# A change to a kernel

A Trainium2 kernel in Tile for eight cores. Each change is traced through the code before it is run; then its result is given, and at the end why.

## The reference

~~~python
import jax
import jax.numpy as jnp
from jax import lax
import numpy as np
D_MODEL = 1024
BATCH = 1
SEQ = 512
DEPTH = 1
CHUNK = 64
EPS = 1e-6
NEG_INF = -1e30
CONV_CH = 512
CONV_K = 31
N_Q_HEADS = 8
N_KV_HEADS = 2
HEAD_DIM = 64
Q_GROUP = N_Q_HEADS // N_KV_HEADS
ATTN_WIDTH = N_Q_HEADS * HEAD_DIM
KV_WIDTH = N_KV_HEADS * HEAD_DIM
WINDOW = 128
WINDOW_CHUNKS = WINDOW // CHUNK
BAND = WINDOW_CHUNKS * CHUNK
N_BRANCH = 2
OFF_CONV = 0
OFF_Q = OFF_CONV + 2 * CONV_CH
OFF_K = OFF_Q + ATTN_WIDTH
OFF_V = OFF_K + KV_WIDTH
OFF_GATE = OFF_V + KV_WIDTH
IN_COLS = OFF_GATE + N_BRANCH * D_MODEL
PEER_HEADS = 8
PEER_NKEYS = 128
PEER_N = PEER_NKEYS * PEER_NKEYS
PEER_QDIM = 256
PEER_HALF = PEER_QDIM // 2
PEER_TOPK = 16
PEER_BLOCK = 128
N_MOD = 6
kernel_name = "hybrid_conv_swa_peer_block"
def rms_norm(x, g):
    x32 = x.astype(jnp.float32)
    y = x32 * lax.rsqrt(jnp.mean(x32 * x32, axis=-1, keepdims=True) + EPS)
    return (y * g.astype(jnp.float32)).astype(x.dtype)
def layer_norm(x, g, b):
    x32 = x.astype(jnp.float32)
    mu = jnp.mean(x32, axis=-1, keepdims=True)
    var = jnp.mean(jnp.square(x32 - mu), axis=-1, keepdims=True)
    y = (x32 - mu) * lax.rsqrt(var + EPS)
    return (y * g.astype(jnp.float32) + b.astype(jnp.float32)).astype(x.dtype)
def alibi_slopes(n):
    return jnp.asarray(2.0 ** (-8.0 * np.arange(1, n + 1) / n), dtype=jnp.float32)
def conformer_conv(a, w_dw, b_dw, ln_g, ln_b, w_pw):
    u = a[..., :CONV_CH] * jax.nn.sigmoid(a[..., CONV_CH:])
    y = lax.conv_general_dilated(
        u, w_dw[:, None, :].astype(u.dtype), window_strides=(1,),
        padding=[(CONV_K - 1, 0)],
        dimension_numbers=("NWC", "WIO", "NWC"), feature_group_count=CONV_CH)
    y = layer_norm(y + b_dw, ln_g, ln_b)
    return jax.nn.silu(y) @ w_pw
def _band(t):
    n_chunks = t.shape[1]
    tp = jnp.pad(t, ((0, 0), (WINDOW_CHUNKS - 1, 0), (0, 0), (0, 0), (0, 0)))
    return jnp.concatenate([tp[:, w:w + n_chunks] for w in range(WINDOW_CHUNKS)], axis=2)
def window_attention(q, k, v, sinks):
    b, s, _ = q.shape
    n_chunks = s // CHUNK
    q = q.reshape(b, n_chunks, CHUNK, N_KV_HEADS, Q_GROUP, HEAD_DIM) * (HEAD_DIM ** -0.5)
    kb = _band(k.reshape(b, n_chunks, CHUNK, N_KV_HEADS, HEAD_DIM))
    vb = _band(v.reshape(b, n_chunks, CHUNK, N_KV_HEADS, HEAD_DIM))
    scores = jnp.einsum("bcqkgd,bcjkd->bkgcqj", q, kb).astype(jnp.float32)
    qi = jnp.arange(CHUNK)[:, None]
    j = jnp.arange(BAND)[None, :]
    dist = jnp.abs(qi + (WINDOW_CHUNKS - 1) * CHUNK - j).astype(jnp.float32)
    valid = (jnp.arange(n_chunks)[:, None] + j // CHUNK - (WINDOW_CHUNKS - 1)) >= 0
    slopes = alibi_slopes(N_Q_HEADS).reshape(N_KV_HEADS, Q_GROUP)
    scores = scores - slopes[:, :, None, None, None] * dist
    scores = jnp.where(valid[:, None, :], scores, NEG_INF)
    sink = sinks.astype(jnp.float32).reshape(N_KV_HEADS, Q_GROUP)[None, :, :, None, None, None]
    m = jnp.maximum(jnp.max(scores, axis=-1, keepdims=True), sink)
    p = jnp.exp(scores - m)
    p = p / (jnp.sum(p, axis=-1, keepdims=True) + jnp.exp(sink - m))
    o = jnp.einsum("bkgcqj,bcjkd->bcqkgd", p.astype(vb.dtype), vb)
    return o.reshape(b, s, ATTN_WIDTH)
def peer(xn, w_pq, sub_keys, u, v):
    b, s, d = xn.shape
    t = b * s
    xf = xn.reshape(t, d)
    q = (xf @ w_pq).reshape(t, PEER_HEADS, 2, PEER_HALF)
    sc = jnp.einsum("thpd,hpnd->thpn", q, sub_keys).astype(jnp.float32)
    vals, idx = lax.top_k(sc, PEER_TOPK)
    cand = (vals[:, :, 0, :, None] + vals[:, :, 1, None, :]).reshape(t, PEER_HEADS, PEER_TOPK * PEER_TOPK)
    cidx = (idx[:, :, 0, :, None] * PEER_NKEYS + idx[:, :, 1, None, :]).reshape(t, PEER_HEADS, PEER_TOPK * PEER_TOPK)
    best, pos = lax.top_k(cand, PEER_TOPK)
    eidx = jnp.take_along_axis(cidx, pos, axis=-1)
    g = jax.nn.softmax(best, axis=-1).astype(xn.dtype)
    n_blk = t // PEER_BLOCK
    eidx = eidx.reshape(n_blk, PEER_BLOCK, PEER_HEADS * PEER_TOPK)
    g = g.reshape(n_blk, PEER_BLOCK, PEER_HEADS * PEER_TOPK)
    xb = xf.reshape(n_blk, PEER_BLOCK, d)
    def block(args):
        xt, it, gt = args
        ue = jnp.take(u, it, axis=0)
        act = jax.nn.gelu(jnp.einsum("td,tkd->tk", xt, ue), approximate=False) * gt
        ve = jnp.take(v, it, axis=0)
        return jnp.einsum("tk,tkd->td", act, ve)
    out = lax.map(block, (xb, eidx, g))
    return out.reshape(b, s, d)
def setup_float32(seed: int = 0) -> dict:
    key = jax.random.key(0)
    ks = jax.random.split(key, 24)
    f32 = jnp.float32
    nrm = lambda k, shape, sc: jax.random.normal(k, shape, f32) * sc
    return {
        "x": nrm(ks[0], (BATCH, SEQ, D_MODEL), 1.0),
        "c": nrm(ks[1], (BATCH, D_MODEL), 1.0),
        "w_ada": nrm(ks[2], (DEPTH, D_MODEL, N_MOD * D_MODEL), D_MODEL ** -0.5),
        "b_ada": nrm(ks[3], (DEPTH, N_MOD * D_MODEL), 0.02),
        "g_norm1": 1.0 + nrm(ks[4], (DEPTH, D_MODEL), 0.02),
        "w_in": nrm(ks[5], (DEPTH, D_MODEL, IN_COLS), D_MODEL ** -0.5),
        "w_dw": nrm(ks[6], (DEPTH, CONV_K, CONV_CH), CONV_K ** -0.5),
        "b_dw": nrm(ks[7], (DEPTH, CONV_CH), 0.02),
        "ln_g": 1.0 + nrm(ks[8], (DEPTH, CONV_CH), 0.02),
        "ln_b": nrm(ks[9], (DEPTH, CONV_CH), 0.02),
        "w_conv_out": nrm(ks[10], (DEPTH, CONV_CH, D_MODEL), CONV_CH ** -0.5),
        "w_attn_out": nrm(ks[11], (DEPTH, ATTN_WIDTH, D_MODEL), ATTN_WIDTH ** -0.5),
        "attn_sinks": nrm(ks[12], (DEPTH, N_Q_HEADS), 0.5),
        "w_out": nrm(ks[13], (DEPTH, D_MODEL, D_MODEL), D_MODEL ** -0.5),
        "g_norm2": 1.0 + nrm(ks[14], (DEPTH, D_MODEL), 0.02),
        "w_pq": nrm(ks[15], (DEPTH, D_MODEL, PEER_HEADS * PEER_QDIM), D_MODEL ** -0.5),
        "sub_keys": nrm(ks[16], (DEPTH, PEER_HEADS, 2, PEER_NKEYS, PEER_HALF), PEER_HALF ** -0.5),
        "peer_u": nrm(ks[17], (DEPTH, PEER_N, D_MODEL), D_MODEL ** -0.5),
        "peer_v": nrm(ks[18], (DEPTH, PEER_N, D_MODEL), PEER_TOPK ** -0.5),
        "g_final": 1.0 + nrm(ks[19], (D_MODEL,), 0.02),
    }
def reference_float32(x, c, w_ada, b_ada, g_norm1, w_in, w_dw, b_dw, ln_g, ln_b, w_conv_out, w_attn_out,
              attn_sinks, w_out, g_norm2, w_pq, sub_keys, peer_u, peer_v, g_final):
    cond = jax.nn.silu(c)
    h = x
    for l in range(DEPTH):
        mod = (cond @ w_ada[l] + b_ada[l])[:, None, :]
        shift1, scale1, gate1, shift2, scale2, gate2 = jnp.split(mod, N_MOD, axis=-1)
        n1 = rms_norm(h, g_norm1[l]) * (1 + scale1) + shift1
        z = n1 @ w_in[l]
        branch_a = conformer_conv(z[..., OFF_CONV:OFF_Q], w_dw[l], b_dw[l], ln_g[l], ln_b[l], w_conv_out[l])
        attn = window_attention(z[..., OFF_Q:OFF_K], z[..., OFF_K:OFF_V], z[..., OFF_V:OFF_GATE], attn_sinks[l])
        branch_b = attn @ w_attn_out[l]
        gates = jax.nn.sigmoid(z[..., OFF_GATE:])
        merged = gates[..., :D_MODEL] * branch_a + gates[..., D_MODEL:] * branch_b
        h = h + gate1 * (merged @ w_out[l])
        n2 = rms_norm(h, g_norm2[l]) * (1 + scale2) + shift2
        h = h + gate2 * peer(n2, w_pq[l], sub_keys[l], peer_u[l], peer_v[l])
    return rms_norm(h, g_final)
_drawn_inputs = setup_float32
def setup_float32(seed=0):
    import zlib
    import numpy as np
    out = dict(_drawn_inputs(seed))
    spreads = {}
    factors = {'b_ada': 2.745,
     'g_norm1': 5.462,
     'b_dw': 6.081,
     'ln_g': 27.589,
     'ln_b': 27.118,
     'attn_sinks': 8.0,
     'g_norm2': 16.569,
     'g_final': 7.839}
    for name, (base, spread) in spreads.items():
        noise = np.random.default_rng([zlib.crc32(name.encode()), seed]).standard_normal(out[name].shape)
        drawn = base * np.exp(spread * noise) if base else spread * noise
        out[name] = jnp.asarray(drawn.astype(out[name].dtype))
    for name, factor in factors.items():
        out[name] = (out[name] * factor).astype(out[name].dtype)
    return out
def setup_inputs():
    return {k: jnp.asarray(v).astype(jnp.bfloat16) for k, v in setup_float32(0).items()}
def reference(**inputs):
    out = reference_float32(**{k: v.astype(jnp.float32) for k, v in inputs.items()})
    return jax.tree.map(lambda v: v.astype(jnp.bfloat16), out)
~~~

## The kernel

This version passes the check below. Parts that the changes do not touch are left out, as marked.

~~~python
import numpy as np
import concourse.bass as bass
from concourse import mybir
BF = mybir.dt.bfloat16
F32 = mybir.dt.float32
I32 = mybir.dt.int32
ALU = mybir.AluOpType
ACT = mybir.ActivationFunctionType
AX = mybir.AxisListType
GROUPS = [list(range(8))]
CORES = ("core_a", "core_b", "hbm")
EPS = 1e-6
def input_shard_spec():
    return {
        "w_dw": (None, None, CORES),
        "b_dw": (None, CORES),
        "attn_sinks": (None, CORES),
        "w_pq": (None, None, CORES),
        "peer_u": (None, CORES, None),
        "peer_v": (None, CORES, None),
    }
def _core_table():
    q = np.arange(64)[:, None]
    j = np.arange(128)[None, :]
    dist = np.abs(q + 64 - j).astype(np.float32)
    out = np.zeros((8, 128, 256), np.float32)
    for h in range(8):
        b = -(2.0 ** (-(h + 1))) * dist
        first = b.copy()
        first[:, :64] = -1e30
        out[h, :64, 0:128], out[h, 64:, 0:128] = first, b
        out[h, :64, 128:256], out[h, 64:, 128:256] = b, b
    return out
def _parity_table():
    out = np.zeros((8, 128, 3), np.float32)
    for h in range(8):
        out[h, :, h % 2] = 1.0
    out[:, :64, 2], out[:, 64:, 2] = 1.0, 0.5
    return out
def kernel(tc, ins, outs):
    nc = tc.nc
    pid = nc.partition_id()
    V, S, T, P, SY = nc.vector, nc.scalar, nc.tensor, nc.gpsimd, nc.sync
# ... lines 44 to 46 left out
    with ExitStack() as st:
        sb = st.enter_context(tc.sbuf_pool(name="sb", bufs=1))
        ps = st.enter_context(tc.psum_pool(name="ps", bufs=1))
        cur = [sb]
        def tl(shape, dt, name, tag=None, bufs=None, pool=None):
            kw = {}
            if tag:
                kw["tag"] = tag
            if bufs:
                kw["bufs"] = bufs
            return (pool or cur[0]).tile(shape, dt, name=name, **kw)
        def mmt(name, shape=(128, 512), dt=F32):
            return ps.tile(list(shape), dt, name=name, tag="mm", bufs=2)
        def hht(name, shape=(128, 512), dt=F32):
            return ps.tile(list(shape), dt, name=name, tag="hh", bufs=3)
        def trt(name, shape=(128, 1024), dt=BF):
            return ps.tile(list(shape), dt, name=name, tag="tr", bufs=2)
        def smt(name, shape, dt=F32):
            return ps.tile(list(shape), dt, name=name, tag="sm", bufs=1)
        def bc(ap, shape):
            return ap.broadcast_to(shape)
        def rsqrt(name, xx, shape, steps=2, fill=lambda: None):
            yy = tl(shape, I32, name + "_y", tag="rq_y" + str(shape[1]))
            V.tensor_scalar(yy[:], xx.bitcast(I32), -0.5, float(0x5F3759DF), ALU.mult, ALU.add)
            yf = yy[:].bitcast(F32)
            uu = tl(shape, F32, name + "_u", tag="rq_u" + str(shape[1]))
            for _ in range(steps):
                fill()
                V.scalar_tensor_tensor(uu[:], yf, -0.5, yf, ALU.mult, ALU.mult)
                fill()
                V.tensor_tensor(uu[:], uu[:], xx, ALU.mult)
                fill()
                V.scalar_tensor_tensor(yf, uu[:], 1.5, yf, ALU.add, ALU.mult)
            return yf
        def after(inst, *befores):
            for b in befores:
                tc.add_manual_dep(inst.ins, b.ins.name,
                                  mybir.DependencyInfo(mybir.DependencyClass.Sync, mybir.DependencyReason.DATA),
                                  reason="load order")
            return inst
        bulk = []
        def load(out, in_, depth=4):
            d = SY.dma_start(out=out, in_=in_)
            if len(bulk) >= depth:
                after(d, bulk[-depth])
            bulk.append(d)
            return d
        def exchange(dst, src, pat, kind):
            with tc.collective(replica_groups=GROUPS, shared_outs=[dst], sems=1) as cc:
                inc = cc.remote_dma_broadcast_einops(dst, src, remote_sem=cc.sems[0], **{kind: pat})
                cc.wait_inc(cc.sems[0], inc, acquire=[dst])
        def alltoall(dst, src):
            exchange(dst, src, "R p S f -> S p R f", "rearrange")
        def allgather(dst, src):
            return exchange(dst, src, "R p f -> S p R f", "repeat")
        wco = tl([128, 2, 4, 1024], BF, "wco", tag="L0")
        wout = tl([128, 8, 1024], BF, "wout", tag="L1")
        ust = [tl([128, 8, 1024], BF, "ust%d" % i, tag="L%d" % (2 + i)) for i in range(2)]
        wpq = tl([128, 8, 256], BF, "wpq")
        uT = tl([128, 8, 2048], BF, "uT")
        n2a = tl([128, 8, 8, 64], BF, "n2a")
        vca = tl([128, 14], F32, "vca")
        vec = tl([128, 24], F32, "vec")
        lnv = tl([128, 9], F32, "lnv")
        mod1 = tl([128, 8, 2], F32, "mod1")
        mod2 = tl([128, 8, 4], F32, "mod2")
        G2 = tl([128, 8], F32, "G2")
        ga1h = tl([128, 8], F32, "ga1h")
        xoT = tl([128, 8, 64], F32, "xoT")
        kT16 = tl([128, 16, 128], BF, "kT16")
        ryy = tl([128, 8, 64], BF, "ryy")
        ryo = tl([128, 8, 64], BF, "ryo")
        rg = tl([128, 8, 128], BF, "rg")
        tab = tl([128, 256], F32, "tab")
        ptab = tl([128, 3], F32, "ptab")
        iota8 = tl([128, 128, 8], BF, "iota8")
        ident = tl([128, 128], BF, "ident")
        on512 = tl([128, 128], BF, "on512")
        on1024 = tl([128, 128], BF, "on1024")
        eps1 = tl([1, 128], BF, "eps1")
        ones1 = tl([1, 128], BF, "ones1")
        iota_i = tl([128, 128], I32, "iota_i")
        iota_b = tl([128, 128], BF, "iota_b")
        iota16 = tl([128, 16, 16], BF, "iota16")
        SEG = [(0, 1, 16), (1, 1, 8), (2, 2, 5), (4, 4, 3), (8, 8, 1)]
        NS = sum(n * m for _, n, m in SEG)
        pos_i = tl([128, NS], I32, "pos_i")
        early = tc.sbuf_pool(name="early", bufs=1)
        cur[0] = early.__enter__()
        manual = st.enter_context(ExitStack())
        ET = mybir.EngineType
        manual.enter_context(tc.manual_schedule(engines={ET.PE, ET.Activation, ET.DVE, ET.SP, ET.Pool}))
        ident_f = tl([128, 128], F32, "ident_f")
        P.memset(ident_f[:], 0.0)
# ... lines 141 to 176 left out
        SY.dma_start(out=rowc[:], in_=ins["c"][0].rearrange("(k p) -> k p", p=128))
        S.dma_start(out=x[:, 0], in_=xr[:, 0])
        S.activation(warm[:], ones1[:], ACT.Tanh)
        bar = ins["b_ada"][0]
        S.dma_start(out=rowb[0:2], in_=bar[bass.ds(pid * 256, 256)].rearrange("(k p) -> k p", p=128))
        S.dma_start(out=rows[0:8], in_=ins["g_norm1"][0].rearrange("(k p) -> k p", p=128))
# ... lines 183 to 192 left out
        def keep_warm(n):
            for _ in range(n):
                T.matmul(idle[:], ones_b[:], up[:, 0:512], start=True, stop=True)
# ... lines 196 to 212 left out
        def xt_pe(t):
            tpx = tpxs[t] = trt("tpx")
            for k in range(8):
                T.transpose(tpx[:, k * 128:(k + 1) * 128], x[:, t, k * 128:(k + 1) * 128], ident[:])
            S.activation(junk[:], x[:, t], ACT.Square, accum_out=ssq[:, t:t + 1])
        def xt_dve(t):
            V.tensor_copy(xT[:, :, t * 128:(t + 1) * 128], tpxs[t][:].rearrange("p (k c) -> p k c", k=8))
        def modulation(w, n, b0, dst, tag, send=True):
            mps = smt("mod_ps" + tag, (128, n, 2))
            for m in range(n):
                for k in range(8):
                    T.matmul(mps[:, m, :], w[:, k, m * 128:(m + 1) * 128], cc2[:, k, :], start=(k == 0), stop=(k == 7))
            own = tl([128, n], F32, "modo" + tag) if send else dst
            V.tensor_tensor(own[:], mps[:, :, 0], bada[:, b0:b0 + n], ALU.add)
            last = V.tensor_tensor(own[:], own[:], mps[:, :, 1], ALU.add)
            if send:
                allgather(dst, own[:])
            return last
        xt_pe(0)
        xt_dve(0)
        tpg = trt("tp_g", (128, 64))
        T.transpose(tpg[:, 0:2], rowb[0:2], ident[0:2, 0:2])
        V.tensor_copy(vca[:, 8:10], tpg[:, 0:2])
        mod_own = modulation(wada, 2, 0, mod1[:], "1")
        xt_pe(1)
        xt_dve(1)
        tpb = trt("tp_b", (128, 64))
        T.transpose(tpb[:, 0:8], rows[0:8], ident[0:8, 0:8])
        V.tensor_copy(vec[:, 0:8], tpb[:, 0:8])
        keep_warm(2)
# ... lines 243 to 246 left out
        W = ins["w_in"][0].rearrange("(k p) n -> p k n", p=128)
# ... lines 248 to 250 left out
        for i in range(7):
            d0, n, off = pieces[i]
            ld = SY.dma_start(out=win[:, :, d0:d0 + n], in_=W[:, :, bass.ds(off, n)])
            if i == 1:
                after(ld, mod_own)
        rows3 = tl([9, 128], BF, "rows3")
        sink = tl([128, 1], BF, "sink")
        wcr = [ins[n][0].rearrange("(r p) n -> p r n", p=128) for n in ("w_conv_out", "w_attn_out")]
        ur = ins["peer_u"][0].rearrange("(i p) d -> p i d", p=128)
        wor = ins["w_out"][0].rearrange("(k p) n -> p k n", p=128)
        wqr = ins["w_pq"][0].rearrange("(k p) n -> p k n", p=128)
        kr = ins["sub_keys"][0].rearrange("h s (g a) d -> (h s g) a d", a=16)
        wada2 = tl([128, 8, 512], BF, "wada2", tag="e1")
        small = [lambda: SY.dma_start(out=rows3[0:4], in_=ins["ln_g"][0].rearrange("(k p) -> k p", p=128)),
                 lambda: SY.dma_start(out=rows3[4:8], in_=ins["ln_b"][0].rearrange("(k p) -> k p", p=128)),
                 lambda: SY.dma_start(out=rows3[8:9, 0:64], in_=ins["b_dw"][:, :]),
                 lambda: SY.dma_start(out=rows3[8:9, 64:128], in_=ins["b_dw"][:, :]),
                 lambda: SY.dma_start(out=tab[:], in_=table[bass.ds(pid, 1)].rearrange("o p j -> (o p) j")),
                 lambda: SY.dma_start(out=sink[:], in_=ins["attn_sinks"][:, :].broadcast_to([128, 1])),
                 lambda: SY.dma_start(out=rowb[2:6], in_=bar[bass.ds(pid * 512 + 2048, 512)].rearrange("(k p) -> k p", p=128)),
                 lambda: SY.dma_start(out=rows[8:16], in_=ins["g_norm2"][0].rearrange("(k p) -> k p", p=128)),
                 lambda: SY.dma_start(out=rows[16:24], in_=ins["g_final"].rearrange("(k p) -> k p", p=128))]
        def next_small():
            if small:
                small.pop(0)()
        for i in range(4):
            load(wada2[:, 2 * i:2 * i + 2], wr[:, 2 * i:2 * i + 2, bass.ds(pid * 512 + 2048, 512)])
            next_small()
        for a in range(2):
            for i in range(4):
                load(wco[:, a, i], wcr[a][:, i])
                next_small()
        mv1 = mod1[:].rearrange("p r m -> p (r m)")
# ... lines 284 to 294 left out
        ms = tl([128, 4], F32, "ms")
        filler = [lambda k=k: V.tensor_scalar(wg[:, k, 128:256], win[:, k, 128:256], G1[:, k:k + 1], None, ALU.mult) for k in range(8)]
        tpw = trt("tp_w", (128, 64))
        T.transpose(tpw[:, 32:48], rows2[:], ident[0:16, 0:16])
        keep_warm(2)
        par = [ptab[:, 0:1], ptab[:, 1:2]]
# ... lines 301 to 303 left out
        dwm = tl([128, 16, 128], BF, "dwm")
        filler[2:2] = [lambda: V.tensor_scalar(wd[:], tpw[:, 32:48], 0.5, None, ALU.mult),
                       lambda: V.tensor_scalar(idp[:, 0], id2[:], par[0], None, ALU.mult),
                       lambda: V.tensor_scalar(idp[:, 1], id2[:], par[1], None, ALU.mult)]
        def dwm_v(r):
            for i in r:
                V.tensor_scalar(dwm[:, i], idpf, wd[:, i:i + 1], None, ALU.mult)
        def fill():
            if filler:
                filler.pop(0)()
        def scale_s(o0, ks):
            for k in ks:
                S.activation(wg[:, k, o0:o0 + 128], win[:, k, o0:o0 + 128], ACT.Copy, scale=G1[:, k:k + 1])
# ... lines 317 to 344 left out
        MB = [(0, 128), (128, 128), (256, 128), (384, 128), (512, 64)]
        bps = {}
        def zmm(m, z=None, ks=range(8), w=None, first=True, last=True):
            o0, n = MB[m]
            z = z or mmt("z%d" % m)
            for k in ks:
                T.matmul(z[:n], wg[:, k, o0:o0 + n] if w is None else w[:, k], xT[:, k, :],
                         start=(k == 0 and first), stop=(k == 7 and last))
            return z
        def zsum(m):
            o0, n = MB[m]
            b = bps[m] = smt("bz%d" % m, (128, 2))
            for k in range(8):
                T.matmul(b[:n], win[:, k, o0:o0 + n], S1[:, k], start=(k == 0), stop=(k == 7))
        def zbias(m):
            n, b = MB[m][1], bps[m]
            sc = {0: 1.0, 4: 1.0, 1: ptab[:, 2:3], 2: 0.5, 3: 0.5}[m]
            V.tensor_scalar(bz[:n, m:m + 1], b[:n, 0:1], b[:n, 1:2], sc, ALU.add, ALU.mult)
# ... lines 363 to 385 left out
        def taps(r):
            for i in r:
                T.matmul(yp[:], dwm[:, i, :], up[:, 2 * i:2 * i + 512], start=(i == 0), stop=(i == 15))
# ... lines 389 to 421 left out
        def exps(r):
            for i in r:
                S.activation(s[:, i], s[:, i], ACT.Exp, bias=nm[:, i:i + 1], accum_out=den[:, i:i + 1])
# ... lines 425 to 432 left out
        misc = [tl([128, 512], F32, "misc%d" % i, tag=t) for i, t in enumerate(("b5", "zcs", "b4"))]
        def ut(n=1, eng="s"):
            for _ in range(n):
                i = ut.i
                ut.i += 1
                tpu = hht("tpu", (128, 1024), BF)
                for k in range(8):
                    T.transpose(tpu[:, k * 128:(k + 1) * 128], ust[i // 8][:, i % 8, k * 128:(k + 1) * 128], ident[:])
                def evac(i=i, tpu=tpu):
                    (S.copy if eng == "s" else V.tensor_copy)(uT[:, :, i * 128:(i + 1) * 128], tpu[:].rearrange("p (k e) -> p k e", k=8))
                if eng == "d":
                    later.append(evac)
                else:
                    evac()
        ut.i = 0
        later = []
        def meansq(name, src, on, n, w=64):
            p = smt(name, (128, w))
            for r in range(n):
                T.matmul(p[:], on[:], src[:, r], start=(r == 0), stop=False)
            T.matmul(p[:], eps1[:], ones1[:, 0:w], start=False, stop=True)
            return p
        sg = tl([128, 8, 2, 64], BF, "sg")
        def gate_mult(g):
            V.tensor_tensor(misc[1 + g][:], zg[g][:], rb[:], ALU.mult)
        def gate_tanh(g):
            return S.activation(sg[:, :, g, :], misc[1 + g][:].rearrange("p (s t) -> p s t", s=8), ACT.Tanh, bias=bz[:, 2 + g:3 + g], scale=0.5)
# ... lines 460 to 519 left out
        own2 = tl([128, 4], F32, "own2")
        dsts = [ryo[:], rgs[0], rgs[1], mod2[:]]
        with tc.collective(replica_groups=GROUPS, shared_outs=dsts, sems=4) as cc:
            def send(j, src, **pat):
                return cc.remote_dma_broadcast_einops(dsts[j], src, remote_sem=cc.sems[j], **pat)
            a2a = dict(rearrange="R p S f -> S p R f")
            S.activation(lt[:], d[:], ACT.Tanh)
            S.copy(so[:].rearrange("p s t -> p (s t)"), op[:])
            incs = [send(0, so[:], **a2a)]
            sent = gate_tanh(0)
            for i in range(3, 5):
                after(load(ust[0][:, i], ur[:, i], 3), sent)
            incs.append(send(1, sg[:, :, 0], **a2a))
            V.scalar_tensor_tensor(sy2[:], lt[:], 1.0, d[:], ALU.add, ALU.mult)
            zbias(3)
            gate_mult(1)
            sent = gate_tanh(1)
            for i in range(5, 14):
                after(load(ust[i // 8][:, i % 8], ur[:, i], 3), sent)
            for i in range(2):
                load(wpq[:, 4 * i:4 * i + 4], wqr[:, 4 * i:4 * i + 4], 3)
            load(ust[1][:, 6], ur[:, 14], 3)
            incs.append(send(2, sg[:, :, 1], **a2a))
            bap = mmt("bap", (128, 8, 64))
            for m in range(8):
                for r in range(4):
                    T.matmul(bap[:, m], wco[:, 0, r, m * 128:(m + 1) * 128], sy2[:, r], start=(r == 0), stop=(r == 3))
            for j in range(2):
                cc.wait_inc(cc.sems[j], incs[j], acquire=[dsts[j]])
            o4 = tl([128, 4, 64], BF, "o4")
            V.tensor_tensor(o4[:], ryo[:, 0::2], ryo[:, 1::2], ALU.add)
            tpr = trt("tp_rowb", (128, 64))
            T.transpose(tpr[:, 0:6], rowb[:], ident[0:6, 0:6])
            V.tensor_copy(vca[:, 10:14], tpr[:, 2:6])
            modulation(wada2, 4, 2, own2[:], "2", False)
            incs.append(send(3, own2[:], repeat="R p f -> S p R f"))
            for j in range(2, 4):
                cc.wait_inc(cc.sems[j], incs[j], acquire=[dsts[j]])
        V.tensor_copy(xoT[:], xT[:, :, bass.ds(pid * 64, 64)])
        bbp = mmt("bbp", (128, 8, 64))
        for m in range(8):
            for r in range(4):
                T.matmul(bbp[:, m], wco[:, 1, r, m * 128:(m + 1) * 128], o4[:, r], start=(r == 0), stop=(r == 3))
        tpb2 = trt("tp_g2", (128, 64))
        T.transpose(tpb2[:, 0:24], rows[:], ident[0:24, 0:24])
        ut(2)
        ut(1, "d")
        early.__exit__(None, None, None)
        cur[0] = st.enter_context(tc.sbuf_pool(name="late", bufs=1, reuse_waits="tile"))
        t1 = tl([128, 8, 64], F32, "t1")
        t2 = tl([128, 8, 64], F32, "t2")
        mg = tl([128, 8, 64], BF, "mg")
        half = [slice(0, 4), slice(4, 8)]
        V.scalar_tensor_tensor(t1[:], rgs[0], 1.0, bap[:], ALU.add, ALU.mult)
        mops = []
        V.scalar_tensor_tensor(t2[:], rgs[1], 1.0, bbp[:], ALU.add, ALU.mult)
        V.tensor_tensor(mg[:], t1[:], t2[:], ALU.add)
        V.tensor_copy(vec[:, 8:24], tpb2[:, 8:24])
        V.scalar_tensor_tensor(G2[:], sc2, 1.0, g2v, ALU.add, ALU.mult)
        V.tensor_scalar(ga1h[:], ga1, 0.5, None, ALU.mult)
        for f in later:
            f()
        h = tl([128, 8, 64], F32, "h")
        hsq = tl([128, 8, 64], BF, "hsq")
        mops = [mmt("mop", (128, 4, 64)) for a in range(2)]
        for a in range(2):
            for m in range(4):
                for k in range(8):
                    T.matmul(mops[a][:, m], wout[:, k, (4 * a + m) * 128:(4 * a + m + 1) * 128], mg[:, k], start=(k == 0), stop=(k == 7))
        for a in range(2):
            for k in range(4):
                V.scalar_tensor_tensor(h[:, 4 * a + k], mops[a][:, k], ga1h[:, 4 * a + k:4 * a + k + 1], xoT[:, 4 * a + k], ALU.mult, ALU.add)
            S.activation(hsq[:, 4 * a:4 * a + 4], h[:, 4 * a:4 * a + 4], ACT.Square)
        ut(2)
        hsp = meansq("hsp", hsq, on1024, 8)
        hn = tl([128, 8, 64], F32, "hn")
        V.tensor_tensor(hn[:], h[:], bc(G2[:].unsqueeze(2), [128, 8, 64]), ALU.mult)
        hr = rsqrt("hr", hsp[:], [128, 64])
        n2 = tl([128, 8, 64], BF, "n2")
        ut(3)
        dsts = [n2a[:, :, ks].rearrange("p r k t -> p r (k t)") for ks in half]
        with tc.collective(replica_groups=GROUPS, shared_outs=dsts, sems=2) as cc:
            incs = []
            for a in range(2):
                ks = half[a]
                V.tensor_tensor(hn[:, ks], hn[:, ks], bc(hr.unsqueeze(1), [128, 4, 64]), ALU.mult)
                last = V.tensor_tensor(n2[:, ks], hn[:, ks], bc(sh2[:, ks].unsqueeze(2), [128, 4, 64]), ALU.add)
                incs.append(cc.remote_dma_broadcast_einops(dsts[a], n2[:, ks].rearrange("p k t -> p (k t)"),
                                                           remote_sem=cc.sems[a], repeat="R p f -> S p R f"))
            for a in range(2):
                cc.wait_inc(cc.sems[a], incs[a], acquire=[dsts[a]])
        keys = tl([128, 16, 128], BF, "keys")
        after(load(ust[1][:, 7], ur[:, 15]), last)
        for i in range(2):
            after(load(keys[:, 8 * i:8 * i + 8], kr[:, 8 * i:8 * i + 8]), last)
        while ut.i < 15:
            ut(1, "vs"[ut.i % 2])
        qs = tl([128, 8, 2, 64], BF, "qs")
        gel = tl([128, 16, 512], BF, "gel", tag="L2", pool=sb)
        def hidden(*tiles):
            for i in tiles:
                hp = hht("hp")
                for k in range(8):
                    T.matmul(hp[:], uT[:, k, i * 128:(i + 1) * 128], n2a[:, :, k, :], start=(k == 0), stop=(k == 7))
                S.activation(gel[:, i], hp[:], ACT.Gelu)
        qps = [mmt("qp") for c in range(2)]
        for a in range(2):
            for c in range(2):
                for k in range(4 * a, 4 * a + 4):
                    T.matmul(qps[c][:], wpq[:, k, c * 128:(c + 1) * 128], n2a[:, :, k, :], start=(k == 0), stop=(k == 7))
        for c in range(2):
            qp = qps[c]
            (V.tensor_copy if c else S.copy)(qs[:, :, c, :], qp[:].rearrange("p (s t) -> p s t", s=8))
        qb = tl([128, 8, 2, 64], BF, "qb")
        alltoall(qb[:].rearrange("p h c t -> p h (c t)"), qs[:].rearrange("p s c t -> p s (c t)"))
        hidden(0)
        tpk = [trt("tpk") for i in range(2)]
        for i in range(2):
            for j in range(8):
                T.transpose(tpk[i][:, j * 128:(j + 1) * 128], keys[:, i * 8 + j], ident[:])
            V.tensor_copy(kT16[:].rearrange("p h (g a) -> p a h g", a=16)[:, i * 8:i * 8 + 8],
                          tpk[i][:].rearrange("p (a h g) -> p a h g", a=8, g=8))
        hidden(1)
        ut(1)
        key = tl([128, 8, 128], I32, "key")
        for i in range(2):
            scp = mmt("scp", (128, 4, 128))
            for g in range(4):
                for h2 in range(2):
                    hd, hf = h2 * 4 + i * 2 + g // 2, g % 2
                    first = T.matmul(scp[h2 * 64:h2 * 64 + 64, g], qb[:, hd, hf], kT16[:, hd * 2 + hf], start=True, stop=True)
            V.scalar_tensor_tensor(key[:, 4 * i:4 * i + 4], scp[:].bitcast(I32), -128, bc(iota_i[:].unsqueeze(1), [128, 4, 128]),
                                   ALU.bitwise_and, ALU.bitwise_or)
        vs = [tl([128, 8, 1024], BF, "v%d" % i, tag="L%d" % i, pool=sb) for i in range(2)]
        vr = ins["peer_v"][0].rearrange("(i p) d -> p i d", p=128)
        for i in range(16):
            after(load(vs[i // 8][:, i % 8], vr[:, i]), first)
        keyf = key[:].bitcast(F32)
        key2 = tl([128, 8, 128], F32, "key2")
        vv = tl([128, 8, 16], F32, "vv")
        def top16(dst, src, tmp, n):
            for g0 in range(0, n, 2):
                for g in (g0, g0 + 1):
                    V.max(dst[:, g, 0:8], src[:, g])
                for g in (g0, g0 + 1):
                    V.match_replace(tmp[:, g], dst[:, g, 0:8], src[:, g], -3e38)
                for g in (g0, g0 + 1):
                    V.max(dst[:, g, 8:16], tmp[:, g])
        top16(vv, keyf, key2, 8)
        vq = vv[:].rearrange("p (h q) k -> p h q k", q=2)
        idi = tl([128, 8, 16], I32, "idi")
        V.tensor_scalar(idi[:], vv[:].bitcast(I32), 127, None, ALU.bitwise_and)
        hidden(2, 3)
        idx = tl([128, 8, 16, 16], BF, "idx", tag="fa", bufs=2)
        S.copy(idx[:], bc(idi[:].unsqueeze(3), [128, 8, 16, 16]))
        cand = tl([128, 4, NS], F32, "cand")
        o = 0
# ... lines 677 to 688 left out
        eb = tl([128, 4, 16], F32, "eb")
        V.tensor_tensor(eb[:], best[:], bc(best[:, :, 0:1], [128, 4, 16]), ALU.subtract)
        hidden(4, 5)
        S.activation(eb[:], eb[:], ACT.Exp)
        pa = tl([128, 4, 2, 16], I32, "pa")
        V.tensor_scalar(pa[:, :, 0], best[:].bitcast(I32), 4, 15, ALU.logical_shift_right, ALU.bitwise_and)
        V.tensor_scalar(pa[:, :, 1], best[:].bitcast(I32), 15, None, ALU.bitwise_and)
        pab = tl([128, 8, 16], BF, "pab")
        V.tensor_copy(pab[:], pa[:].rearrange("p h q k -> p (h q) k"))
        msk = tl([128, 8, 16, 16], BF, "msk", tag="fa", bufs=2)
        V.tensor_tensor(msk[:], bc(pab[:].unsqueeze(2), [128, 8, 16, 16]), bc(iota16[:].unsqueeze(1), [128, 8, 16, 16]), ALU.is_equal)
        V.tensor_tensor(msk[:], msk[:], idx[:], ALU.mult)
        for w in (8, 4, 2):
# ... lines 702 to 708 left out
        V.reciprocal(esum[:], esum[:])
        V.tensor_tensor(pk[:, 2].rearrange("p (h k) -> p h k", h=4), eb[:], bc(esum[:].unsqueeze(2), [128, 4, 16]), ALU.mult)
        hidden(6, 7, 8)
        tpq = trt("tpq", (128, 3, 64))
        for q in range(3):
            for h2 in range(2):
                a = h2 * 64
                T.transpose(tpq[a:a + 64, q], pk[a:a + 64, q], ident[a:a + 64, a:a + 64])
        pkT = tl([128, 3, 64], BF, "pkT")
        V.tensor_copy(pkT[:], tpq[:])
        arxb = tl([128, 8 * 16 * 64], BF, "arxb", tag="L3", pool=sb)
        CH = [(0, 32), (32, 16), (48, 16)]
        arx = [arxb[:, 128 * t0:128 * (t0 + n)].rearrange("p (r i t) -> p r i t", r=8, i=16) for t0, n in CH]
        for c, (c0, cn) in enumerate(CH):
            asnd = tl([128, 8, 16, cn], BF, "asnd%d" % c)
            asv = asnd[:].rearrange("p s i t -> p (s i) t")
            for g in range(cn // 8):
                t0 = c0 + g * 8
                oj = tl([128, 128, 8], BF, "oj", bufs=2)
                oi = tl([128, 128, 8], BF, "oi", bufs=2)
                def pbc(q):
                    return bc(pkT[:, q, t0:t0 + 8].unsqueeze(1), [128, 128, 8])
                V.tensor_tensor(oi[:], iota8[:], pbc(0), ALU.is_equal)
                V.tensor_tensor(oj[:], iota8[:], pbc(1), ALU.is_equal)
# ... lines 733 to 735 left out
                for q4 in range(2):
                    ap_ = mmt("aps", (128, 4, 128))
                    for tt in range(4):
                        T.matmul(ap_[:, tt], oj[:, :, q4 * 4 + tt], oi[:, :, q4 * 4 + tt], start=True, stop=True)
                    S.copy(asv[:, :, g * 8 + q4 * 4:g * 8 + q4 * 4 + 4], ap_[:].rearrange("p t i -> p i t"))
            alltoall(arx[c].rearrange("p r i t -> p r (i t)"), asnd[:].rearrange("p s i t -> p s (i t)"))
        h2 = tl([128, 8, 64], F32, "h2")
        fsq = tl([128, 8, 64], BF, "fsq")
        gelt = gel[:].rearrange("p i (r t) -> p i r t", r=8)
        outr = outs[0][0].rearrange("(r t) d -> t r d", r=8)
        def tk(c):
            return slice(CH[c][0], CH[c][0] + CH[c][1])
        def gate_experts(c):
            for i in range(16):
                g4 = gelt[:, i, :, tk(c)]
                V.tensor_tensor(g4, g4, arx[c][:, :, i, :], ALU.mult)
        def project(c, d0, n, between={}, send=True):
            cn = CH[c][1]
            osnd = tl([128, 8, n * cn], BF, "osnd", tag="osnd", bufs=2)
            orx = tl([128, 8, n * cn], BF, "orx", tag="orx", bufs=2)
            ov = osnd[:].rearrange("p s (d t) -> p s d t", d=n)
            for dd in range(n):
                db = d0 + dd
                opp = hht("opp", (128, 8, cn))
                for i in range(16):
                    T.matmul(opp[:], vs[i // 8][:, i % 8, db * 128:(db + 1) * 128], gelt[:, i, :, tk(c)], start=(i == 0), stop=(i == 15))
                S.activation(ov[:, :, dd, :], opp[:], ACT.Copy, scale=ga2[:, db:db + 1])
                if dd in between:
                    between[dd]()
            if send:
                alltoall(orx[:], osnd[:])
                return c, d0, n, orx
            return c, d0, n, orx, osnd
        def combine(c, d0, n, orx, last=False):
            cn = CH[c][1]
            dbs = slice(d0, d0 + n)
            if last:
                osum = mmt("osp", (128, n * cn))
                for r in range(8):
                    T.matmul(osum[:], ident[:], orx[:, r], start=(r == 0), stop=(r == 7))
            else:
                osum = tl([128, n * cn], F32, "osum%d" % (n * cn))
                V.tensor_reduce(osum[:], orx[:].rearrange("p r x -> p x r"), AX.X, ALU.add)
            V.tensor_tensor(h2[:, dbs, tk(c)], osum[:].rearrange("p (d t) -> p d t", d=n), h[:, dbs, tk(c)], ALU.add)
            V.tensor_tensor(fsq[:, dbs, tk(c)], h2[:, dbs, tk(c)], h2[:, dbs, tk(c)], ALU.mult)
        fbs = {}
        def normalize(c):
            cn = CH[c][1]
            fsp = meansq("fsp", fsq[:, :, tk(c)], on1024, 8, cn)
            fo = tl([128, 8, cn], F32, "fo%d" % cn, bufs=2)
            V.tensor_tensor(fo[:], h2[:, :, tk(c)], bc(gfv.unsqueeze(2), [128, 8, cn]), ALU.mult)
            fr = rsqrt("fr%d" % c, fsp[:], [128, cn])
            fbs[c] = tl([128, 2, 4, cn], BF, "fb%d" % cn, bufs=2)
            fov = fo[:].rearrange("p (k b) t -> p b k t", b=2)
            for b in range(2):
                V.tensor_tensor(fbs[c][:, b], fov[:, b], bc(fr.unsqueeze(1), [128, 4, cn]), ALU.mult)
        def rows_of(c):
            cn = CH[c][1]
            m = 32 // cn
            np_ = 128 // m
            tpf = trt("tpf", (128, 2, 128))
            for a in range(np_ // 32):
                for b in range(2):
                    T.transpose(tpf[32 * a:32 * a + 32, b], fbs[c][:, b, m * a:m * (a + 1)].rearrange("p k t -> p (k t)"), ident[:])
            fs = tl([128, 256], BF, "fs", bufs=2)
            V.tensor_copy(fs[0:np_], tpf[0:np_].rearrange("p a b -> p (a b)"))
            fa = tl([128, 8, 256], BF, "fa", tag="fa", bufs=2)
            return fa[0:np_], fs[0:np_]
        def write(c, fa, engines):
            cn = CH[c][1]
            for a in range(4):
                engines[a % len(engines)].dma_start(out=outr[tk(c)][:, :, a * 256:(a + 1) * 256], in_=fa[a * cn:a * cn + cn])
        def exchange2(c, fa, fs, orx, osnd):
            with tc.collective(replica_groups=GROUPS, shared_outs=[fa, orx[:]], sems=2) as cc:
                i0 = cc.remote_dma_broadcast_einops(fa, fs, remote_sem=cc.sems[0], repeat="R p f -> S p R f")
                i1 = cc.remote_dma_broadcast_einops(orx[:], osnd[:], remote_sem=cc.sems[1], rearrange="R p S f -> S p R f")
                cc.wait_inc(cc.sems[0], i0, acquire=[fa])
                cc.wait_inc(cc.sems[1], i1, acquire=[orx[:]])
        for c in range(3):
            gate_experts(c)
        rows = {}
        def take_rows(c):
            rows[c] = rows_of(c)
        p0 = project(0, 0, 4)
        p1 = project(0, 4, 4, {2: lambda: combine(*p0)})
        p2 = project(1, 0, 4, {2: lambda: combine(*p1), 3: lambda: normalize(0)})
        *p3, osnd3 = project(1, 4, 4, {1: lambda: combine(*p2), 2: lambda: take_rows(0)}, send=False)
        exchange2(0, *rows[0], p3[3], osnd3)
        p4 = project(2, 0, 5, {2: lambda: write(0, rows[0][0], [SY]), 3: lambda: (combine(*p3), normalize(1))})
        *p5, osnd5 = project(2, 5, 3, {1: lambda: take_rows(1)}, send=False)
        exchange2(1, *rows[1], p5[3], osnd5)
        combine(*p4)
        warm2 = mmt("warm2")
        for i in range(4):
            T.matmul(warm2[:], ident[:], gel[:, 15], start=True, stop=True)
        combine(*p5, last=True)
        normalize(2)
        take_rows(2)
        write(1, rows[1][0], [SY])
        allgather(*rows[2])
        write(2, rows[2][0], [SY, S])
~~~

## The check

Each version is built for the chip and then run in the instruction-level simulator with its race detector on. The run must end, and the outputs must be finite and agree with the reference within bounds. A version can fail by a data race, a semaphore race, a deadlock, NaN or inf, wrong values, a read of memory that it has not written, or a refusal by the build. The simulator fills memory that was never written with NaN and refuses most reads of bytes that still belong to an earlier tile. Tile gives a tile its slot at its first write; tiles of one tag take their slots in the order in which the code first writes them, while other ready work may be reordered; a deadlock over slots is found when the kernel is built.

## Change 1, to the kernel above

~~~diff
--- before.py
+++ after.py
@@ -16,6 +16,7 @@
         "b_dw": (None, CORES),
         "attn_sinks": (None, CORES),
         "w_pq": (None, None, CORES),
+        "sub_keys": (None, CORES, None, None, None),
         "peer_u": (None, CORES, None),
         "peer_v": (None, CORES, None),
     }
@@ -114,6 +115,7 @@
         ga1h = tl([128, 8], F32, "ga1h")
         xoT = tl([128, 8, 64], F32, "xoT")
         kT16 = tl([128, 16, 128], BF, "kT16")
+        kTo = tl([128, 2, 128], BF, "kTo")
         ryy = tl([128, 8, 64], BF, "ryy")
         ryo = tl([128, 8, 64], BF, "ryo")
         rg = tl([128, 8, 128], BF, "rg")
@@ -259,7 +261,7 @@
         ur = ins["peer_u"][0].rearrange("(i p) d -> p i d", p=128)
         wor = ins["w_out"][0].rearrange("(k p) n -> p k n", p=128)
         wqr = ins["w_pq"][0].rearrange("(k p) n -> p k n", p=128)
-        kr = ins["sub_keys"][0].rearrange("h s (g a) d -> (h s g) a d", a=16)
+        keys = tl([128, 2, 128], BF, "keys")
         wada2 = tl([128, 8, 512], BF, "wada2", tag="e1")
         small = [lambda: SY.dma_start(out=rows3[0:4], in_=ins["ln_g"][0].rearrange("(k p) -> k p", p=128)),
                  lambda: SY.dma_start(out=rows3[4:8], in_=ins["ln_b"][0].rearrange("(k p) -> k p", p=128)),
@@ -268,6 +270,7 @@
                  lambda: SY.dma_start(out=tab[:], in_=table[bass.ds(pid, 1)].rearrange("o p j -> (o p) j")),
                  lambda: SY.dma_start(out=sink[:], in_=ins["attn_sinks"][:, :].broadcast_to([128, 1])),
                  lambda: SY.dma_start(out=rowb[2:6], in_=bar[bass.ds(pid * 512 + 2048, 512)].rearrange("(k p) -> k p", p=128)),
+                 lambda: SY.dma_start(out=keys[:], in_=ins["sub_keys"][0][0].rearrange("s n d -> n s d")),
                  lambda: SY.dma_start(out=rows[8:16], in_=ins["g_norm2"][0].rearrange("(k p) -> k p", p=128)),
                  lambda: SY.dma_start(out=rows[16:24], in_=ins["g_final"].rearrange("(k p) -> k p", p=128))]
         def next_small():
@@ -548,6 +551,10 @@
                 cc.wait_inc(cc.sems[j], incs[j], acquire=[dsts[j]])
             o4 = tl([128, 4, 64], BF, "o4")
             V.tensor_tensor(o4[:], ryo[:, 0::2], ryo[:, 1::2], ALU.add)
+            bbp = mmt("bbp", (128, 8, 64))
+            for m in range(8):
+                for r in range(4):
+                    T.matmul(bbp[:, m], wco[:, 1, r, m * 128:(m + 1) * 128], o4[:, r], start=(r == 0), stop=(r == 3))
             tpr = trt("tp_rowb", (128, 64))
             T.transpose(tpr[:, 0:6], rowb[:], ident[0:6, 0:6])
             V.tensor_copy(vca[:, 10:14], tpr[:, 2:6])
@@ -556,10 +563,10 @@
             for j in range(2, 4):
                 cc.wait_inc(cc.sems[j], incs[j], acquire=[dsts[j]])
         V.tensor_copy(xoT[:], xT[:, :, bass.ds(pid * 64, 64)])
-        bbp = mmt("bbp", (128, 8, 64))
-        for m in range(8):
-            for r in range(4):
-                T.matmul(bbp[:, m], wco[:, 1, r, m * 128:(m + 1) * 128], o4[:, r], start=(r == 0), stop=(r == 3))
+        tpk = trt("tpk", (128, 2, 128))
+        for a in range(2):
+            T.transpose(tpk[:, a], keys[:, a], ident[:])
+        S.copy(kTo[:], tpk[:])
         tpb2 = trt("tp_g2", (128, 64))
         T.transpose(tpb2[:, 0:24], rows[:], ident[0:24, 0:24])
         ut(2)
@@ -598,7 +605,8 @@
         n2 = tl([128, 8, 64], BF, "n2")
         ut(3)
         dsts = [n2a[:, :, ks].rearrange("p r k t -> p r (k t)") for ks in half]
-        with tc.collective(replica_groups=GROUPS, shared_outs=dsts, sems=2) as cc:
+        dsts.append(kT16[:].rearrange("p (r s) n -> p r (s n)", r=8))
+        with tc.collective(replica_groups=GROUPS, shared_outs=dsts, sems=3) as cc:
             incs = []
             for a in range(2):
                 ks = half[a]
@@ -606,13 +614,10 @@
                 last = V.tensor_tensor(n2[:, ks], hn[:, ks], bc(sh2[:, ks].unsqueeze(2), [128, 4, 64]), ALU.add)
                 incs.append(cc.remote_dma_broadcast_einops(dsts[a], n2[:, ks].rearrange("p k t -> p (k t)"),
                                                            remote_sem=cc.sems[a], repeat="R p f -> S p R f"))
-            for a in range(2):
+            incs.append(cc.remote_dma_broadcast_einops(dsts[2], kTo[:].rearrange("p s n -> p (s n)"), remote_sem=cc.sems[2], repeat="R p f -> S p R f"))
+            for a in range(3):
                 cc.wait_inc(cc.sems[a], incs[a], acquire=[dsts[a]])
-        keys = tl([128, 16, 128], BF, "keys")
-        after(load(ust[1][:, 7], ur[:, 15]), last)
-        for i in range(2):
-            after(load(keys[:, 8 * i:8 * i + 8], kr[:, 8 * i:8 * i + 8]), last)
-        while ut.i < 15:
+        while ut.i < 12:
             ut(1, "vs"[ut.i % 2])
         qs = tl([128, 8, 2, 64], BF, "qs")
         gel = tl([128, 16, 512], BF, "gel", tag="L2", pool=sb)
@@ -624,21 +629,18 @@
                 S.activation(gel[:, i], hp[:], ACT.Gelu)
         qps = [mmt("qp") for c in range(2)]
         for a in range(2):
+            if a:
+                ut(2)
             for c in range(2):
                 for k in range(4 * a, 4 * a + 4):
                     T.matmul(qps[c][:], wpq[:, k, c * 128:(c + 1) * 128], n2a[:, :, k, :], start=(k == 0), stop=(k == 7))
+        ut(1, "v")
         for c in range(2):
             qp = qps[c]
             (V.tensor_copy if c else S.copy)(qs[:, :, c, :], qp[:].rearrange("p (s t) -> p s t", s=8))
         qb = tl([128, 8, 2, 64], BF, "qb")
         alltoall(qb[:].rearrange("p h c t -> p h (c t)"), qs[:].rearrange("p s c t -> p s (c t)"))
         hidden(0)
-        tpk = [trt("tpk") for i in range(2)]
-        for i in range(2):
-            for j in range(8):
-                T.transpose(tpk[i][:, j * 128:(j + 1) * 128], keys[:, i * 8 + j], ident[:])
-            V.tensor_copy(kT16[:].rearrange("p h (g a) -> p a h g", a=16)[:, i * 8:i * 8 + 8],
-                          tpk[i][:].rearrange("p (a h g) -> p a h g", a=8, g=8))
         hidden(1)
         ut(1)
         key = tl([128, 8, 128], I32, "key")
@@ -720,7 +722,7 @@
         CH = [(0, 32), (32, 16), (48, 16)]
         arx = [arxb[:, 128 * t0:128 * (t0 + n)].rearrange("p (r i t) -> p r i t", r=8, i=16) for t0, n in CH]
         for c, (c0, cn) in enumerate(CH):
-            asnd = tl([128, 8, 16, cn], BF, "asnd%d" % c)
+            asnd = tl([128, 8, 16, cn], BF, "asnd%d" % c, tag="asnd%d" % c)
             asv = asnd[:].rearrange("p s i t -> p (s i) t")
             for g in range(cn // 8):
                 t0 = c0 + g * 8
@@ -779,32 +781,33 @@
             V.tensor_tensor(h2[:, dbs, tk(c)], osum[:].rearrange("p (d t) -> p d t", d=n), h[:, dbs, tk(c)], ALU.add)
             V.tensor_tensor(fsq[:, dbs, tk(c)], h2[:, dbs, tk(c)], h2[:, dbs, tk(c)], ALU.mult)
         fbs = {}
-        def normalize(c):
+        BW = [2, 2, 4]
+        def normalize(c, fsp=None):
             cn = CH[c][1]
-            fsp = meansq("fsp", fsq[:, :, tk(c)], on1024, 8, cn)
+            fsp = fsp or meansq("fsp", fsq[:, :, tk(c)], on1024, 8, cn)
             fo = tl([128, 8, cn], F32, "fo%d" % cn, bufs=2)
             V.tensor_tensor(fo[:], h2[:, :, tk(c)], bc(gfv.unsqueeze(2), [128, 8, cn]), ALU.mult)
             fr = rsqrt("fr%d" % c, fsp[:], [128, cn])
-            fbs[c] = tl([128, 2, 4, cn], BF, "fb%d" % cn, bufs=2)
-            fov = fo[:].rearrange("p (k b) t -> p b k t", b=2)
-            for b in range(2):
-                V.tensor_tensor(fbs[c][:, b], fov[:, b], bc(fr.unsqueeze(1), [128, 4, cn]), ALU.mult)
+            bw = BW[c]
+            fbs[c] = tl([128, bw, 8 // bw, cn], BF, "fb%d" % cn, bufs=2)
+            V.tensor_tensor(fbs[c][:].rearrange("p b k t -> p k b t"), fo[:].rearrange("p (k b) t -> p k b t", b=bw),
+                            bc(fr.unsqueeze(1).unsqueeze(1), [128, 8 // bw, bw, cn]), ALU.mult)
         def rows_of(c):
-            cn = CH[c][1]
+            cn, bw = CH[c][1], BW[c]
             m = 32 // cn
-            np_ = 128 // m
-            tpf = trt("tpf", (128, 2, 128))
+            np_ = 8 // bw * cn
+            tpf = trt("tpf", (128, bw, 128))
             for a in range(np_ // 32):
-                for b in range(2):
+                for b in range(bw):
                     T.transpose(tpf[32 * a:32 * a + 32, b], fbs[c][:, b, m * a:m * (a + 1)].rearrange("p k t -> p (k t)"), ident[:])
-            fs = tl([128, 256], BF, "fs", bufs=2)
-            V.tensor_copy(fs[0:np_], tpf[0:np_].rearrange("p a b -> p (a b)"))
-            fa = tl([128, 8, 256], BF, "fa", tag="fa", bufs=2)
-            return fa[0:np_], fs[0:np_]
+            fs = tl([128, 512], BF, "fs", bufs=2)
+            V.tensor_copy(fs[0:np_, 0:128 * bw], tpf[0:np_].rearrange("p a b -> p (a b)"))
+            fa = tl([128, 8, 256], BF, "fa", tag="fa", bufs=2) if bw == 2 else tl([128, 8, 512], BF, "fa4", tag="asnd0")
+            return fa[0:np_], fs[0:np_, 0:128 * bw]
         def write(c, fa, engines):
-            cn = CH[c][1]
-            for a in range(4):
-                engines[a % len(engines)].dma_start(out=outr[tk(c)][:, :, a * 256:(a + 1) * 256], in_=fa[a * cn:a * cn + cn])
+            cn, w = CH[c][1], 128 * BW[c]
+            for a in range(8 // BW[c]):
+                engines[a % len(engines)].dma_start(out=outr[tk(c)][:, :, a * w:(a + 1) * w], in_=fa[a * cn:a * cn + cn])
         def exchange2(c, fa, fs, orx, osnd):
             with tc.collective(replica_groups=GROUPS, shared_outs=[fa, orx[:]], sems=2) as cc:
                 i0 = cc.remote_dma_broadcast_einops(fa, fs, remote_sem=cc.sems[0], repeat="R p f -> S p R f")
@@ -828,8 +831,14 @@
         warm2 = mmt("warm2")
         for i in range(4):
             T.matmul(warm2[:], ident[:], gel[:, 15], start=True, stop=True)
+        fsp = smt("fsp", (128, 16))
+        T.matmul(fsp[:], eps1[:], ones1[:, 0:16], start=True, stop=False)
+        for r in range(5):
+            T.matmul(fsp[:], on1024[:], fsq[:, r, tk(2)], start=False, stop=False)
         combine(*p5, last=True)
-        normalize(2)
+        for r in range(5, 8):
+            T.matmul(fsp[:], on1024[:], fsq[:, r, tk(2)], start=False, stop=(r == 7))
+        normalize(2, fsp)
         take_rows(2)
         write(1, rows[1][0], [SY])
         allgather(*rows[2])
~~~

### Trace

**Step 1. Hunks in order.**
- Spec: `sub_keys` is split on its head axis.
- `kTo` [128,2,128] BF is new in pool `sb`, 512 B per partition.
- View `kr` goes. `keys` becomes [128,2,128], made while `cur[0]` is `early`.
- `small` gains a load of `keys`.
- `bbp` (tag `mm`) moves into the four-way collective, after `o4`.
- New `tpk` (tag `tr`), two transposes and `S.copy` into `kTo`.
- The n2 collective gets a third destination, `kT16`, and `sems=3`.
- Removed after it: the old `keys` tile, the load of `ust[1][:, 7]`, and two key loads. `while ut.i < 15` becomes 12.
- `ut(2)` enters the qp loop and `ut(1, "v")` follows it. The old key transposes go.
- `asnd%d` gets explicit tags.
- `BW`, `normalize`, `rows_of`, `write`: chunk 2 uses four blocks. `fs` is 512 wide. `fa4` has tag `asnd0`.
- The tail builds `fsp` in two parts.

**Step 2. Sharded keys.** Does `ins["sub_keys"][0][0]` still name a head? With 8 heads over 8 cores each core holds one, so it is [2,128,128], and "s n d -> n s d" gives [128,2,128], the shape of `keys`. The list `small` now has 10 entries. `next_small()` runs 4 times for `wada2` and 8 times for `wco`, 12 in all, so every entry is popped. `keys` is written before `T.transpose(tpk[:, a], keys[:, a], ident[:])`, and that read comes before `early.__exit__`.

**Step 3. Key layout.** `tpk[:, a]` is (d, n) for half a. Core r sends 256 columns to `kT16` viewed as "p (r s) n -> p r (s n)", so head r, half s sits at index 2r+s. The reader uses `kT16[:, hd * 2 + hf]`: for hd=7, hf=1 this is 15, core 7's half 1. Column n is the key number. `cc.wait_inc(cc.sems[2], ...)` with `acquire=[dsts[2]]` runs inside `for a in range(3)`, before any `scp` matmul. Three destinations use three separate semaphores.

**Step 4. PSUM around the moves.** Tag `mm` has two slots. `bap` takes one and `bbp` the other, in the same order as before. Both are read by the `t1` and `t2` operations, and `mop` comes later. Tag `tr`: `tpr` is freed by the copy into `vca`, `tpk` by `S.copy`, while `tpb2` holds the other slot until the `vec` copy. The PE operations before those copies do not need a third `tr` slot, since `ut` uses `hh`. `bbp` reads `o4`, which comes from `ryo` after `wait_inc` for j=0, and `wco`, loaded earlier. ScalarE may read PSUM by the Trainium skill's PSUM page, and its output `kTo` is SBUF. No cycle appears.

**Step 5. Removed block and its waits.** Three loads went: two for keys, replaced by step 2, and `after(load(ust[1][:, 7], ur[:, 15]), last)`. Who writes `ust[1][:, 7]` now? The printed loads of `ust` are:
- `range(3, 5)`: blocks 3 and 4, into `ust[0]`.
- `range(5, 14)`: blocks 5 to 7 into `ust[0]`, 8 to 13 into `ust[1][:, 0]` to `[:, 5]`.
- `load(ust[1][:, 6], ur[:, 14])`: block 14.

Blocks 0 to 2 are loaded in left-out lines. The diff adds no load of `ur[:, 15]`. The only printed writer of that eighth was the removed line.

**Step 6. Is block 15 still read?** The loop ends at `ut.i` = 12, the count before it being at most that if the left-out calls keep it there. Printed calls alone give 2+1+2+3 = 8. Then:
- a=1 in the qp loop: `ut(2)`, i = 12 and 13.
- `ut(1, "v")`: i = 14, from `ust[1][:, 6]`, which is loaded.
- `ut(1)` after `hidden(1)`: i = 15, source `ust[15 // 8][:, 15 % 8]` = `ust[1][:, 7, k*128:(k+1)*128]` for k = 0..7.

If the count were already above 12 the last index would be larger, which does not remove i = 15. So PE transposes 2048 B per partition that no printed line writes. The result goes to `uT[:, :, 1920:2048]`, which the projection needs, since `gel` has 16 tiles and `project` multiplies all of `range(16)`.

**Step 7. Could something else have filled it?** `ust[1]` has tag `L3` in `sb`. The later L3 tile `arxb` is first written after this read. An earlier L3 tenant, if a left-out line makes one, would leave bytes of another tile; otherwise the bytes are the simulator's NaN filling. A hidden load of block 15 would duplicate the load that was removed; the left-out lines cannot be read here. Either way the read is of bytes the tile never wrote, and any NaN in `gel` comes only after it.

**Step 8. Four-block rows for chunk 2.** cn=16, bw=4: np_ = 2*16 = 32, m = 2. One group a=0 transposes `fbs[2][:, b, 0:2]`, 32 columns, into `tpf[0:32, b]`, b = 0..3. `tpf` is 1024 B per partition and fits a bank. Row k*16+t, column b*128+p holds feature (4k+b)*128+p, and `write` sends `fa[a*16:a*16+16]` to columns a*512, a = 0, 1. This agrees. For c=0, np_ = 128; for c=1, np_ = 64, as before. The multiply has three free dimensions in each operand, and the Trainium skill's page on DVE operands gives this instruction three 3-D patterns.

**Step 9. `fa4` on tag `asnd0`.** Both are 8*512*2 = 8192 B = 8*16*32*2. `fa4` is first written by the last allgather, long after chunk 0's alltoall has sent `asnd0`. The late pool loses 4096 B of keys and gains 1024 B of `fs`; `early` plus `sb` grows by 1 KiB, and that total cannot be formed.

**Step 10. Split `fsp`.** `start=True` is on the eps matmul. Rows 0 to 4 were written by `combine(*p4)` (0, 5), rows 5 to 7 by `combine(*p5)` (5, 3). The `osp` group between them is in an `mm` bank, so its start flag does not clear the `sm` bank's bits; the Trainium skill's PSUM page limits clearing to one bank. The previous `fsp` was consumed in `normalize(1)`.

**Step 11. Weighing.** Keys, layout, rows and the split sum trace clean. The lost load of block 15 is a certain fault on every schedule by the printed lines: the last `ut(1)` reads `ust[1][:, 7]` unwritten. The forecast is that the check fails first at this read, with NaN in the output as the alternative way it may be reported.

Verdict before the run: it reads memory that it has not written, or goes out of bounds (chance of passing: 4 in 100).

### Result

The version produced NaN or inf.

~~~text
concourse.bass_interp.WorkerFailure: Worker process crashed during simulation: 1 (exit code 1), 2 (exit code 1), 3 (exit code 1), 4 (exit code 1), 5 (exit code 1), 6 (exit code 1), 7 (exit code 1), 8 (exit code 1)
Worker 1 raised bass_rust.NonfiniteError: tpu_1141 has 131072 nan elements, 100%
(The other workers' errors are in this exception's `raised`, and on stderr.)
~~~

## Trying a fix

Steps 5 to 7 found it: `tpu_1141` has 131072 = 128 × 1024 elements, one whole `tpu` block, and 100% NaN fits block 15, transposed from the never-loaded `ust[1][:, 7]`. A repair must supply that load before `ut(1)`; its former place keeps its ordering on `last`.

~~~diff
--- before.py
+++ after.py
@@ -618,4 +618,5 @@
             for a in range(3):
                 cc.wait_inc(cc.sems[a], incs[a], acquire=[dsts[a]])
+        after(load(ust[1][:, 7], ur[:, 15]), last)
         while ut.i < 12:
             ut(1, "vs"[ut.i % 2])
~~~

The load fills all 1024 columns of the eighth block in program order before the transposes of block 15, so their reads wait for it. It needs no new space, and `last` is computed before it, so no cycle is expected. What remains is a fault that the NaN hid in the later part: the four-block rows, `fa4` on the slot of `asnd0`, or the split `fsp`. Those trace clean, so passing is likely. Chance of passing: 88 in 100.

The patched version passed the check.

The run confirms that the one restored load removes the NaN and that the version passes with sharded keys and the other hunks kept; it was not run on a chip. The patch cures the fault. It gives up no part of the change's aim, only the removal of this line. A place beside the load of `ur[:, 14]` also looks open, but was not run. No hunk was tested alone.

## Why change 1 failed

The deciding rule is the check's: memory never written is held as NaN, and a transpose copies what it reads into PSUM, where the error was raised. Before the change, the deleted `after(load(ust[1][:, 7], ur[:, 15]), last)` stood ahead of the `ut(1)` that reads the block, and Tile ordered that read after the load.

On a chip the harm is real by the code (not run): `uT[:, :, 1920:2048]` would hold transposed leftover SBUF bytes, which `hidden` turns into `gel[:, 15]` and `project` sums into the result with finite but wrong or non-finite values.

The trace in hindsight. The forecast had the fault right, but its verdict named a read of unwritten memory, and step 11 kept NaN in the output as "the alternative way it may be reported". The error was NaN, raised at a PSUM tile on the way and not at the output. Steps 5 and 6 decided the case and hold. Step 7's open choice between another tile's bytes and NaN filling is settled for NaN, and its doubt about a hidden load of block 15 is settled by that NaN and by the pass of the patched version. Step 6 rests on the printed `ut` calls for the count before the loop (8), and step 5 leaves blocks 0 to 2 to left-out lines. Step 9 could not form the space total; the patched version built and passed.

To carry over. When a block of loads is deleted because one operand has a new source, list every destination the block wrote, and for each one still read later, name its remaining writer, running the index of the last read by hand.
